# A change to a kernel

A Trainium2 kernel in raw Bass. Each change is traced through the code before it is run; then its result is given, and at the end why.

## The inputs

From the reference program:

~~~python
D_MODEL = 1024
BATCH = 1
SEQ = 512
DEPTH = 1
CHUNK = 64
A_HEADS = 8
A_HEAD_DIM = 64
A_WIDTH = A_HEADS * A_HEAD_DIM
A_LEFT_CHUNKS = 8
A_BAND = (A_LEFT_CHUNKS + 1) * CHUNK
REL_CLIP = 128
B_BLOCK = 128
B_GROUPS = 4
B_WIDTH = D_MODEL // 2
B_GROUP_DIM = B_WIDTH // B_GROUPS
C_WIDTH = D_MODEL // 2
C_BLOCKS = 8
C_BLOCK_DIM = C_WIDTH // C_BLOCKS
CONV_WIDTH = 4
LRU_C = 8.0
N_BRANCH = 3
IN_COLS = 3 * A_WIDTH + 2 * B_WIDTH + 2 * C_WIDTH + N_BRANCH * D_MODEL
N_GROUPS = 4
EXPERTS_PER_GROUP = 4
N_EXPERTS = N_GROUPS * EXPERTS_PER_GROUP
TOP_K = 2
D_EXPERT = D_MODEL // 2
EPS = 1e-6
kernel_name = 'hybrid_streaming_gated_trunk'
~~~

The reference program's inputs, by name, type and shape:

~~~text
x: float32 [1, 512, 1024]
norm1_g: float32 [1, 1024]
w_in: float32 [1, 1024, 6656]
b_gate: float32 [1, 3, 1024]
rel_bias: float32 [1, 8, 257]
sgu_norm_g: float32 [1, 512]
sgu_w: float32 [1, 4, 128, 128]
sgu_b: float32 [1, 4, 128]
conv_w: float32 [1, 4, 512]
conv_b: float32 [1, 512]
rg_wa: float32 [1, 8, 64, 64]
rg_ba: float32 [1, 512]
rg_wx: float32 [1, 8, 64, 64]
rg_bx: float32 [1, 512]
rg_lambda: float32 [1, 512]
w_branch: float32 [1, 3, 512, 1024]
w_out: float32 [1, 1024, 1024]
norm2_g: float32 [1, 1024]
router_grp_w: float32 [1, 1024, 4]
router_grp_b: float32 [1, 4]
router_exp_w: float32 [1, 1024, 16]
router_exp_b: float32 [1, 16]
exp_w_gate: float32 [1, 16, 1024, 512]
exp_w_up: float32 [1, 16, 1024, 512]
exp_w_down: float32 [1, 16, 512, 1024]
final_norm_g: float32 [1024]
~~~

## The kernel

This version passes the check below. Parts that the changes do not touch are left out, as marked.

~~~python
from collections import namedtuple
from contextlib import ExitStack
import concourse.bass as bass
from concourse import mybir
F32 = mybir.dt.float32
F32R = mybir.dt.float32r
BF16 = mybir.dt.bfloat16
I32 = mybir.dt.int32
ALU = mybir.AluOpType
ACT = mybir.ActivationFunctionType
AX = mybir.AxisListType
P = 128
TOK = 512
NT = TOK // P
D = 1024
# ... lines 16 to 18 left out
DH = AW // HEADS
CHUNK = 64
NPAIR = AW // P
# ... lines 22 to 24 left out
NG = 4
EPG = 4
NE = NG * EPG
# ... lines 28 to 34 left out
PER_PAIR = 5
# ... lines 36 to 42 left out
PER_TILE = 12
PAIRED = 14
XR, KK, QQ, UU, XG = range(PER_PAIR)
BRANCH_ORDER = (2, 1, 0)
GROUPS = (((0, 3),), ((1, 3),), ((0, 1), (1, 1)), ((0, 2), (0, 0)), ((1, 2), (1, 0)))
TOGETHER = ((0, 1), (2,), (3, 4))
PER_ATT = len(GROUPS)
# ... lines 50 to 52 left out
    at, out = 0, []
# ... lines 54 to 60 left out
MAX_TILES = NE + OVER
PER_EXPERT = TOK // P
SLOT_TILES = NE * PER_EXPERT
# ... lines 64 to 66 left out
LAST_BLOCKS = (((1, "g", 0, 0), (1, "g", 2, 0))
               + tuple((0, "d", 2 * (r % 2), 512 * (r // 2)) for r in range(4))
               + ((1, "g", 4, 0), (1, "g", 6, 0))
               + tuple((1, "u", 4 * (r % 2), 256 * (r // 2)) for r in range(4))
# ... lines 71 to 78 stand in the diff
    w_out = a["w_out"][0]
    w_g, w_u, w_d = a["exp_w_gate"][0], a["exp_w_up"][0], a["exp_w_down"][0]
    ctx = ExitStack()
    with ctx:
        def sem(name):
            return ctx.enter_context(nc.semaphore(name))
        def psum(name, shape, dt=F32):
            return ctx.enter_context(nc.psum_tensor(name, shape, dt))
        def sb(stack, name, shape, dt=F32):
            return stack.enter_context(nc.sbuf_tensor(name, shape, dt))
        par = sb(ctx, "par", [P, N_PAR])
        chan = sb(ctx, "chan", [P, 8, NPAIR])
        w_first = sb(ctx, "w_first", [P, 2, NT])
        raw = sb(ctx, "raw", [P, 6, 1024])
# ... lines 93 to 96 left out
        stat = sb(ctx, "stat", [P, 8, NT])
        minus_half = sb(ctx, "minus_half", [P, 1])
        slot_idx = sb(ctx, "slot_idx", [P, 2 * NT], I32)
# ... lines 100 to 106 left out
            x0 = sb(s0, "x0", [P, NT, D])
# ... lines 108 to 134 left out
        with ExitStack() as s2:
            x_rows = sb(s2, "x_rows", [P, NT, D])
# ... lines 137 to 141 left out
            xn2 = sb(s2, "xn2", [P, NT, D])
            g2_rows = sb(s2, "g2_rows", [P, D])
            gf_rows = sb(s2, "gf_rows", [P, D])
            xn2T = sb(s2, "xn2T", [P, 2, D])
            quarters = xn2T[:, :, :].rearrange("p a (b n) -> p (a b) n", n=512)
            route = sb(s2, "route", [P, 26, NT * NE])
# ... lines 148 to 151 left out
            block_table = sb(s2, "block_table", [P, 32], I32)
# ... lines 153 to 157 left out
            silu = sb(s2, "silu", [P, DE])
            hid = sb(s2, "hid", [P, DE])
# ... lines 160 to 171 stand in the diff
            return x[:, k:k + PLACED[g], :].rearrange("p k n -> p (k n)")
        with ExitStack() as s3:
            sb(s3, "pad_a3", [P, AREA_A])
            raw_mg = sb(s3, "raw_mg", [P, 8, 1024])
# ... lines 176 to 190 left out
            return gate_buf[:, 3, :] if k % 2 == 0 else macc[:, 0, :]
# ... lines 192 to 198 stand in the diff
            "hi_act lo_pool lo_dve w_used taken "
            "ident_done consts_pool consts_dve zero_done zeros_stored "
# ... lines 201 to 205 left out
            "gate_ready wb_taken macc_done mg_hi_done mg_done x_again x2_ps x2_done x2g_done x2_sq x2_stat x2_rstd xn2_done "
            "tile0_where turned_ps turned_done logits_ps picked counts_ps routed "
# ... lines 208 to 219 stand in the diff
        odd_buf = [raw[:, n, :] for n in (5, 0, 1, 2, 3)] + [raw_mg[:, n, :] for n in range(7)]
        EVEN, ODD = (even_buf, even_in), (odd_buf, odd_in)
        def raw_buf(b):
            return raw[:, b % RAW_MIX, :] if b < B_EXP else even_buf[b - B_EXP]
        def landed(eng, b):
            if b < B_EXP:
                eng.wait_ge(raw_in[b % RAW_MIX], 16 * (b // RAW_MIX + 1))
# ... lines 227 to 241 stand in the diff
            (bufs, sems), count = (at.here, at.here_count) if r < PER_TILE else (at.then, at.then_count)
            return bufs[r % PER_TILE], sems[r % PER_TILE], count
# ... lines 244 to 256 left out
        def split_hi_loop(at, r):
            buf, landed_in, count = place(at, r)
# ... lines 259 to 275 left out
        def gate_steps(r):
            first = PER_ATT * (NPAIR - 1)
            return [first + r] if r < 6 else [first + 6, first + 7] if r == 6 else []
        block = ctx.enter_context(nc.Block())
        @block.sync
        def _(sp):
# ... lines 282 to 290 left out
            def tile_source(e, before, r):
                if r < 4:
                    return rows2(w_g[e], 2 * r, 0)
                if r < 8:
# ... lines 295 to 301 stand in the diff
                load(B_SV + kp, rows2(w_in, 2 * kp, SV0), 2)
# ... lines 303 to 325 left out
            for j in range(NPAIR):
                for r, c0 in enumerate((XR0, K0, Q0, U0, XG0)):
# ... lines 328 to 334 stand in the diff
                    sp.dma_start(x_rows[:, :, :], a["x"][0].rearrange("(t p) n -> p t n", p=P))\
# ... lines 336 to 345 left out
            for r in range(8):
                if r == 3:
                    sp.wait_ge(S["w_used"], B_OUT)
# ... lines 349 to 366 stand in the diff
                sp.wait_ge(S["xT_ps"], turned)
                sp.dma_start(dst, slots[bass.ds(block * P, P), :]).then_inc(landed_in, 16)
# ... lines 369 to 373 left out
            def load_tile(i, places, tiles_back, e, before, next_block=None):
                for r in range(PER_TILE):
# ... lines 376 to 380 left out
                    lo_wait_loop(sp, i, r - tiles_back * PER_TILE)
                    load_block(places, r, tile_source(e, before, r))
            sp.sem_inc(S["x_even_in"], 16)
            sp.wait_ge(S["scattered"], 16 * 2 * NT)
            load_rows(PER_EXPERT, x_odd, S["x_odd_in"], 1)
            for r in range(8, PER_TILE):
# ... lines 387 to 393 stand in the diff
                if r < 8:
# ... lines 395 to 401 left out
            n_stop = sp.value_load(tile_table[0:1, 0:1], min_val=NE - PAIRED, max_val=MAX_TILES - PAIRED)
            with sp.Fori(1, n_stop) as n:
                e = sp.value_load(tile_table[0:1, bass.ds(n + PAIRED, 1)], min_val=0, max_val=NE - 1)
                before = sp.value_load(tile_table[0:1, bass.ds(n + (PAIRED - 1), 1)], min_val=0, max_val=NE - 1)
                block = sp.value_load(block_table[0:1, bass.ds(n + (PAIRED + 1), 1)], min_val=0,
                                      max_val=SLOT_TILES - 1)
                load_tile(n + (PAIRED - 1), EVEN, 1, e, before, block)
            last = sp.value_load(tile_table[0:1, bass.ds(n_stop + PAIRED, 1)], min_val=0, max_val=NE - 1)
            before = sp.value_load(tile_table[0:1, bass.ds(n_stop + (PAIRED - 1), 1)], min_val=0, max_val=NE - 1)
            for s, (e, what, k0, c0) in enumerate(LAST_BLOCKS):
                lo_wait_loop(sp, n_stop + (PAIRED - 1), s - PER_TILE)
                expert = (before, last)[e]
                if what == "u":
                    sp.dma_start(even_buf[s % PER_TILE].rearrange("p (k n) -> p k n", k=4),
                                 w_u[expert, k0 * P:(k0 + 4) * P, c0:c0 + 256].rearrange("(k p) n -> p k n", p=P))\
# ... lines 417 to 427 stand in the diff
            pool.memset(minus_half[:, :], -0.5).then_inc(S["consts_pool"], 1)
# ... lines 429 to 431 left out
            pool.wait_ge(S["consts_pool"], 1)
# ... lines 433 to 462 left out
            for r, (base, pattern) in enumerate((
# ... lines 464 to 470 left out
                pool.iota(route[:, 19 + r, 0:n], pattern=pattern, base=base, channel_multiplier=0,
                          allow_small_or_imprecise_dtypes=True)\
                    .then_inc(S["consts_pool"], 1)
            pool.iota(count_row[:, :], pattern=[[1, P]], base=1, channel_multiplier=0,
# ... lines 475 to 485 stand in the diff
            def x2_power(t):
# ... lines 487 to 489 left out
            def scatter(t):
                if t == 0:
                    pool.wait_ge(S["zeros_stored"], 16 * (SLOT_TILES + 1))
                pool.wait_ge(S["xn2_done"], t + 1)
                pool.wait_ge(S["routed"], t + 1)
                for k in range(2):
                    pool.indirect_dma_start(
                        slots, bass.IndirectOffsetOnAxis(ap=slot_idx[:, 2 * t + k:2 * t + k + 1], axis=0),
                        xn2[:, t, :], None).then_inc(S["scattered"], 16)
            x2_power(0)
            for t in range(1, NT):
# ... lines 501 to 513 stand in the diff
                        info, bass.IndirectOffsetOnAxis(ap=info_idx[:, 0, 2 * t + k:2 * t + k + 1], axis=0),
# ... lines 515 to 579 stand in the diff
# ... lines 580 to 787 left out
            def silu_part(used):
                act.wait_ge(S["w_used"], used)
                act.activation(silu[:, :], ps[:, 0, :], ACT.Silu).then_inc(S["silu_done"], 1)
            def hT_hi_part(n):
                act.wait_ge(S["hT_ps"], n)
                act.activation(hT_hi[:, :, :].rearrange("p k n -> p (k n)"), ps[:, 2, :], ACT.Copy)\
                   .then_inc(S["hT_hi_done"], 1)
            def y_part(used, at, block):
# ... lines 796 to 804 stand in the diff
                act.activation(tile0_part(xT_hi, g), ps[:, 5 + g, 0:P * PLACED[g]], ACT.Copy)\
                   .then_inc(S["xT0_hi_done"], 1)
                if g == 1:
                    act.wait_ge(S["exp_in"], 2)
                    act.activation(route[:, 4, 0:4 * NG], route[:, 3, 0:4 * NG], ACT.Exp)\
                       .then_inc(S["exp_done"], 1)
                    act.activation(route[:, 12, :], route[:, 10, :], ACT.Exp).then_inc(S["exp_done"], 1)
                    act.activation(att[:, 0, 0:1], minus_half[:, :], ACT.Silu)
            act.sem_inc(S["xT_hi_done"], 1)
            for r in range(1, 8):
# ... lines 815 to 818 left out
                else:
                    split_hi_loop(at_odd(0), r + AHEAD - 8)
                if r == 4:
# ... lines 822 to 831 stand in the diff
                    if r == 4:
                        hT_hi_part(i)
                    if r == 6 and block is None:
# ... lines 835 to 847 stand in the diff
            tiles = n_stop + PAIRED
            with act.Fori(2, PAIRED // 2) as q:
# ... lines 850 to 853 left out
            def hT_hi_half(h):
                act.wait_ge(S["hT_ps"], tiles + h)
                act.activation(hT_hi[:, 2 * h:2 * h + 2, :].rearrange("p k n -> p (k n)"), ps[:, 2 + h, 0:2 * P], ACT.Copy)\
                   .then_inc(S["hT_hi_done"], 1)
            at = at_last(n_stop)
            hT_hi_part(at.i)
            for s in range(1, PER_TILE + 1):
# ... lines 861 to 894 stand in the diff
               .then_inc(S["z_norm"], 1)
        @block.tensor
        def _(pe):
# ... lines 898 to 1182 left out
            def tile(at, hi=xT_hi, lo=xT_lo):
                i = at.i
                for r in range(PER_TILE):
                    if r == 0:
                        pe.wait_ge(S["xT_done"], i + 1)
                        pe.wait_ge(S["silu_done"], i)
                    if r == 4:
                        turn_h(i)
                    if r == 8:
                        turn_x(at.x, at.x_in, at.x_count)
                        pe.wait_ge(S["hT_done"], i)
                    lo_wait_loop(pe, i, r)
                    slot = (8 + r) % HI_SLOTS
                    if r < 8:
                        expert_block(slot, r // 4, 2 * (r % 4), KD, hi, lo)
                    else:
                        expert_block(slot, 5 + (r - 8) // 2, 2 * (r % 2), DE // P, hT_hi, hT_lo)
# ... lines 1200 to 1227 left out
            for s, (e, what, k0, c0) in enumerate(LAST_BLOCKS):
# ... lines 1229 to 1234 left out
                else:
# ... lines 1236 to 1242 stand in the diff
                    expert_block(slot, 5 + c0 // 512, k0, DE // P, hT_hi, hT_lo)
# ... lines 1244 to 1248 left out
        def _(dve):
            chained = [0]
            def link(ins):
                chained[0] += 1
                ins.then_inc(S["dve_chain"], 1)
                dve.wait_ge(S["dve_chain"], chained[0])
# ... lines 1255 to 1406 left out
            def c_out(j):
                dve.wait_ge(S["taken"], pair_block(j, XG) + 1)
                dve.tensor_tensor(gx[:, :], gx[:, :], conv[:, :], ALU.mult).then_inc(S["c_mid"], 1)
            def b_out(j):
                dve.wait_ge(S["mix_ps"], j + 1)
                dve.wait_ge(S["u_done"], j + 1)
                link(dve.tensor_tensor(rgate[:, :].rearrange("p (n t) -> p n t", n=NT),
                                       ps[:, 2, :].rearrange("p (n t) -> p n t", n=NT),
                                       sgu_b_sb[:, j, :].unsqueeze(1).to_broadcast([P, NT, P]), ALU.add))
                dve.tensor_tensor(gu[:, :], gu[:, :], rgate[:, :], ALU.mult).then_inc(S["b_mid"], 1)
            def lo_parts(j):
# ... lines 1418 to 1421 left out
                dve.tensor_tensor(br_lo[:, 1, j, :], gu[:, :], br_hi[:, 1, j, :].bitcast(F32), ALU.subtract)\
# ... lines 1423 to 1430 stand in the diff
                    if r == UU and j > 0:
                        if j > 1:
                            a_out_lo(j - 2)
# ... lines 1434 to 1439 stand in the diff
                            convolve(j, step)
# ... lines 1441 to 1468 left out
            def mg_lo_part(k):
                dve.wait_ge(S["mg_hi_done"], k + 1)
                dve.scalar_tensor_tensor(out=mg_lo[:, k, :], in0=macc_of(k), scalar=0.5,
                                         in1=mg_hi[:, k, :].bitcast(F32), op0=ALU.mult, op1=ALU.subtract)\
                   .then_inc(S["mg_done"], 1)
# ... lines 1474 to 1486 stand in the diff
                        for c in range(2):
# ... lines 1488 to 1493 left out
            dve.wait_ge(S["w_used"], B_OUT + 4)
            def row(n, *shape):
                size = 1
                for x in shape:
                    size *= x
                flat = route[:, n:n + 2, :].rearrange("p a b -> p (a b)")[:, 0:size] if size > NT * NE \
                    else route[:, n, 0:size]
                if len(shape) == 2:
                    return flat.rearrange("p (a b) -> p a b", a=shape[0])
                return flat
            def spread(x, *shape):
                return x.unsqueeze(2).to_broadcast([P, *shape])
            def four(n):
                return route[:, 2, NT * n:NT * (n + 1)]
# ... lines 1508 to 1582 left out
            def last_tile_rows():
                for n in range(2):
                    link(dve.tensor_tensor(last_rows[:, n:n + 1], last_rows[:, n:n + 1], last_rows[:, 2:3], ALU.max))
                    dve.tensor_scalar(last_rows[:, n:n + 1], last_rows[:, n:n + 1], float(P), float(n * P),
                                      ALU.mult, ALU.add)
            def info_rows():
                at = info_idx[:, 0, :]
                dve.tensor_scalar(at, slot_idx[:, :], P - 1, 6, ALU.bitwise_and, ALU.logical_shift_left)
# ... lines 1591 to 1624 stand in the diff
                              g2_col.unsqueeze(2).to_broadcast([P, KD, NG + NE]), ALU.mult)\
# ... lines 1626 to 1670 left out
            for g in range(3):
# ... lines 1672 to 1674 left out
                dve.tensor_tensor(tile0_part(xT_lo, g), ps[:, 5 + g, 0:P * PLACED[g]],
# ... lines 1676 to 1694 stand in the diff
                    split_lo_loop(at, r + AHEAD)
                    if r == 5:
                        hT_lo_part(i)
                    if r == 8:
                        dve.wait_ge(S["hT_ps"], i)
                        hidden(loop_block(i, 8), i + 1)
                    if r == 9:
                        xT_lo_part(i + 2)
# ... lines 1703 to 1707 left out
# ... lines 1708 to 1718 stand in the diff
            with dve.Fori(1, n_stop) as n:
                tile(at_last(n))
            def hidden_half(h):
                at = slice(256 * h, 256 * (h + 1))
                dve.wait_ge(S["w_used"], loop_block(tiles, 2 * h - 2))
# ... lines 1724 to 1726 left out
                dve.wait_ge(S["hT_hi_done"], tiles + h)
# ... lines 1728 to 1732 left out
            for s in range(PER_TILE + 1):
# ... lines 1734 to 1736 left out
                if s == 9:
                    dve.wait_ge(S["hT_ps"], at.i)
                    dve.wait_ge(S["silu_done"], tiles)
                    hidden_half(0)
# ... lines 1741 to 1755 stand in the diff
                dve.scalar_tensor_tensor(out=z_home[:, at], in0=ps[:, 5 + c, :], scalar=last_info[:, 1:2].bitcast(F32),
                                         in1=z_home[:, at], op0=ALU.mult, op1=ALU.add).then_inc(S["z_sum"], 1)
            def z_weigh(c):
                at = slice(512 * c, 512 * (c + 1))
# ... lines 1760 to 1785 stand in the diff
# ... lines 1786 to 1799 left out
~~~

## The check

Each version is built for the chip and then run in the instruction-level simulator with its race detector on. The run must end, and the outputs must be finite and agree with the reference within bounds. A version can fail by a data race, a semaphore race, a deadlock, NaN or inf, wrong values, a read of memory that it has not written, or a refusal by the build. The simulator fills memory that was never written with NaN and refuses most reads of bytes that still belong to an earlier tile.

## Change 1, to the kernel above

~~~diff
--- before.py
+++ after.py
@@ -71,8 +71,8 @@
                + tuple((1, "d", 2 * (r // 2), 512 * (r % 2)) for r in range(4)))
 def build(nc, a, out):
     slots = nc.dram_tensor("slots", [SLOT_TILES * P, D], F32, kind="Internal").ap()
-    acc = nc.dram_tensor("acc", [TOK + P, D], F32, kind="Internal").ap()
-    info = nc.dram_tensor("info", [P * SLOT_TILES, 2], I32, kind="Internal").ap()
+    last_x = nc.dram_tensor("last_x", [P, D], F32, kind="Internal").ap()
+    info = nc.dram_tensor("info", [P * SLOT_TILES, 4], I32, kind="Internal").ap()
     toep = nc.dram_tensor("toep", [HEADS, 3 * P], F32, kind="Internal").ap()
     w_in = a["w_in"][0]
     w_branch = a["w_branch"][0]
@@ -160,12 +160,12 @@
             y_tile = sb(s2, "y_tile", [P, D])
             raw_c = sb(s2, "raw_c", [P, 4, 1024])
             count_row = sb(s2, "count_row", [P, P])
-            slot_info = sb(s2, "slot_info", [P, SLOT_TILES, 2], I32)
-            pick_info = sb(s2, "pick_info", [P, NT, 2, 2], I32)
+            slot_info = sb(s2, "slot_info", [P, SLOT_TILES, 4], I32)
+            pick_info = sb(s2, "pick_info", [P, NT, 2, 4], I32)
             info_idx = sb(s2, "info_idx", [P, 2, 2 * NT], I32)
-            tokens = sb(s2, "tokens", [P, 1], I32)
             out_rows = sb(s2, "out_rows", [P, NT], I32)
-            last_info = sb(s2, "last_info", [P, 2], I32)
+            last_places = sb(s2, "last_places", [P, NT], I32)
+            last_info = sb(s2, "last_info", [P, 4], I32)
         g2_col = route[:, 24, 40:40 + KD]
         def tile0_part(x, g):
             k = sum(PLACED[:g])
@@ -192,7 +192,7 @@
         def probs_of(n):
             return probs_third[:, :] if n % 3 == 2 else probs[:, n % 3, :]
         info_words = slot_info[:, :, :].rearrange("p b n -> p (b n)")
-        y_home, z_home, y_weighed, z_weighed = xn2[:, 2, :], xn2[:, 3, :], raw_mg[:, 1, :], raw_mg[:, 0, :]
+        y_home, z_home, z_weighed = xn2[:, 2, :], xn2[:, 3, :], raw_mg[:, 0, :]
         ps = psum("ps", [P, 8, 512])
         S = {n: sem(n) for n in (
             "g1_spread ones_done x0_sq_done x0_stat x0_rstd x0_norm x0_turned xn_hi_done xn_done "
@@ -208,12 +208,13 @@
             "xT0_ps xT0_hi_done xT0_done "
             "exp_in exp_done scattered tab "
             "x_even_in x_odd_in xT_ps xT_hi_done xT_done silu_done hid_done hT_ps hT_hi_done hT_done "
-            "acc_in info_filled weighed info_out info_in tokens_in y_act y_added z_in "
-            "y_sq y_stat y_rstd y_weighed y_norm_act y_norm_dve z_sum z_weighed z_norm out_rows_in y_out z_out pool_chain dve_chain").split()}
+            "info_filled info_out info_in y_act y_stored last_x_out last_info_in z_in early_in "
+            "y_sq y_stat y_rstd y_norm z_sum z_weighed z_norm y_out dve_chain").split()}
         raw_in = [sem(f"raw_in{s}") for s in range(RAW_MIX)]
         even_in = [sem(f"even_in{s}") for s in range(PER_TILE)]
         odd_in = [sem(f"odd_in{s}") for s in range(PER_TILE)]
-        rows_in = [sem(f"rows_in{s}") for s in range(NT)]
+        x0_in = [sem(f"x0_in{s}") for s in range(NT)]
+        rows_in = [sem(f"rows_in{t}") for t in range(NT)]
         even_buf = ([raw_a[:, n, :] for n in range(3)] + [raw_c[:, n, :] for n in range(4)] + [raw[:, 4, :]]
                     + [raw_mg[:, 7, :], macc[:, :, :].rearrange("p a n -> p (a n)")]
                     + [xn2T[:, n, :] for n in range(2)])
@@ -227,15 +228,17 @@
             else:
                 eng.wait_ge(even_in[b - B_EXP], 16)
         x_even, x_odd = (xn2[:, n, :] for n in range(2))
-        At = namedtuple("At", "i here here_count then then_count x x_in x_count")
+        At = namedtuple("At", "i here here_count then then_count x x_in x_count y_count")
         def at_even(q):
-            return At(2 * q, EVEN, 16 * q + 16, ODD, 16 * q + 16, x_odd, S["x_odd_in"], 16 * q + 16)
+            return At(2 * q, EVEN, 16 * q + 16, ODD, 16 * q + 16, x_odd, S["x_odd_in"], 16 * q + 16,
+                      32 * q)
         def at_odd(q):
-            return At(2 * q + 1, ODD, 16 * q + 16, EVEN, 16 * q + 32, x_even, S["x_even_in"], 16 * q + 32)
+            return At(2 * q + 1, ODD, 16 * q + 16, EVEN, 16 * q + 32, x_even, S["x_even_in"], 16 * q + 32,
+                      32 * q + 16)
         def at_last(n):
             count = 16 * (PAIRED // 2)
             return At(n + (PAIRED - 1), EVEN, n * 16 + count, EVEN, n * 16 + (count + 16),
-                      x_even, S["x_even_in"], n * 16 + (count + 16))
+                      x_even, S["x_even_in"], n * 16 + (count + 16), n * 16 + 16 * (PAIRED - 1))
         def loop_block(i, r):
             return i * PER_TILE + (B_EXP + 8 + r - PER_TILE)
         def place(at, r):
@@ -295,7 +298,7 @@
                     return rows2(w_u[e], 2 * (r - 4), 0)
                 return rows2(w_d[before], 2 * (r % 2), 512 * ((r - 8) // 2))
             for t in range(NT):
-                sp.dma_start(x0[:, t, :], a["x"][0, t * P:(t + 1) * P, :]).then_inc(rows_in[t], 16)
+                sp.dma_start(x0[:, t, :], a["x"][0, t * P:(t + 1) * P, :]).then_inc(x0_in[t], 16)
                 if t == 0:
                     load(B_SV, rows2(w_in, 0, SV0), 2)
             for kp in range(1, 4):
@@ -328,7 +331,7 @@
                     load(pair_block(j, r), cols(c0 + j * P), KD)
                 for n in range(j * SLOT_TILES // NPAIR, (j + 1) * SLOT_TILES // NPAIR):
                     sp.dma_start(slots[n * P:(n + 1) * P, :], raw[:, 4, :]).then_inc(S["zeros_stored"], 16)
-            sp.dma_start(acc[TOK:TOK + P, :], raw[:, 4, :]).then_inc(S["zeros_stored"], 16)
+            sp.dma_start(last_x, raw[:, 4, :]).then_inc(S["zeros_stored"], 16)
             for m in range(NPAIR):
                 if m == 2:
                     sp.wait_ge(S["a_ready"], NPAIR)
@@ -349,18 +352,10 @@
                 if r == 7:
                     sp.wait_ge(S["mg_done"], KD)
                 load_block(EVEN, r, tile_source(0, 0, r))
-            def store_x2(half, t0, t1):
-                at = slice(512 * half, 512 * (half + 1))
-                sp.wait_ge(S["x2_done"], NT * half + t1)
-                sp.dma_start(acc[t0 * P:t1 * P, at].rearrange("(t p) n -> p t n", p=P), x_rows[:, t0:t1, at])\
-                  .then_inc(S["acc_in"], 16)
             for r in range(8):
                 if 1 <= r <= RAW_MIX:
                     lo_wait(sp, B_EXP - RAW_MIX + r - 1)
                 if r == RAW_MIX + 1:
-                    store_x2(0, 0, NT)
-                    for t in range(NT - 1):
-                        store_x2(1, t, t + 1)
                     sp.wait_ge(S["w_used"], B_EXP)
                 load_block(ODD, r, tile_source(1, 0, r))
             def load_rows(block, dst, landed_in, turned):
@@ -387,7 +382,6 @@
                 load_block(ODD, r, tile_source(1, 0, r))
                 sp.sem_inc(even_in[r], 16)
             load_rows(2 * PER_EXPERT, x_even, S["x_even_in"], 1)
-            store_x2(1, NT - 1, NT)
             for r in range(PER_TILE):
                 if r == 8:
                     rows_after(2, EVEN)
@@ -417,11 +411,7 @@
                       .then_inc(even_in[s % PER_TILE], 16)
                 else:
                     load_block(EVEN, s % PER_TILE, rows2((w_g if what == "g" else w_d)[expert], k0, c0))
-            sp.wait_ge(S["y_added"], n_stop * 16 + 16 * (PAIRED - 1))
-            for t in range(NT):
-                sp.dma_start(x_rows[:, t, :], acc[t * P:(t + 1) * P, :]).then_inc(rows_in[t], 16)
-            sp.wait_ge(S["y_out"], 16 * NT)
-            sp.wait_ge(S["z_out"], 16)
+            sp.wait_ge(S["y_out"], 16 * (NT + 1))
         @block.gpsimd
         def _(pool):
             pool.memset(ident[:, :], 0.0).then_inc(S["ident_done"], 1)
@@ -475,11 +465,12 @@
                       allow_small_or_imprecise_dtypes=True).then_inc(S["consts_pool"], 1)
             pool.iota(slot_info[:, :, 0], pattern=[[0, SLOT_TILES]], base=TOK, channel_multiplier=1)\
                 .then_inc(S["consts_pool"], 1)
-            pool.memset(slot_info[:, :, 1], 0).then_inc(S["consts_pool"], 1)
+            pool.memset(slot_info[:, :, 1:4], 0).then_inc(S["consts_pool"], 1)
+            pool.memset(pick_info[:, :, :, 3], 0).then_inc(S["consts_pool"], 1)
             for t in range(NT):
                 pool.iota(pick_info[:, t, :, 0], pattern=[[0, 2]], base=t * P, channel_multiplier=1)\
                     .then_inc(S["consts_pool"], 1)
-            pool.wait_ge(S["consts_pool"], 17)
+            pool.wait_ge(S["consts_pool"], 18)
             pool.dma_start(info.rearrange("(p b) n -> p (b n)", p=P), info_words).then_inc(S["info_filled"], 16)
             for b in range(B_OUT + AHEAD + 1, B_EXP):
                 split_lo(pool, b)
@@ -501,13 +492,12 @@
                 x2_power(t)
                 scatter(t - 1)
             scatter(NT - 1)
-            chained = [0]
-            def link(ins):
-                chained[0] += 1
-                ins.then_inc(S["pool_chain"], 1)
-                pool.wait_ge(S["pool_chain"], chained[0])
+            for k in range(2):
+                pool.tensor_copy(pick_info[:, :, k, 2], slot_idx[:, :].rearrange("p (t k) -> p t k", k=2)[:, :, 1 - k])\
+                    .then_inc(S["consts_pool"], 1)
             pool.wait_ge(S["info_filled"], 16)
-            pool.wait_ge(S["weighed"], 2)
+            pool.wait_ge(S["consts_pool"], 20)
+            pool.wait_ge(S["routed"], NT + 1)
             for t in range(NT):
                 for k in range(2):
                     pool.indirect_dma_start(
@@ -515,65 +505,63 @@
                         pick_info[:, t, k, :], None).then_inc(S["info_out"], 16)
             pool.wait_ge(S["info_out"], 16 * 2 * NT)
             pool.dma_start(info_words, info.rearrange("(p b) n -> p (b n)", p=P)).then_inc(S["info_in"], 16)
-            pool.wait_ge(S["info_in"], 16)
-            def add_result(j, block, rows=y_home):
-                if j is not first:
-                    pool.wait_ge(S["y_added"], j * 16)
-                pool.tensor_copy(tokens[:, :], info_words[:, bass.ds(block * 2, 1)]).then_inc(S["tokens_in"], 1)
-                pool.wait_ge(S["acc_in"], 16 * (NT + 1))
-                pool.wait_ge(S["tokens_in"], j + 1)
-                pool.wait_ge(S["y_act"], j + 1)
-                pool.indirect_dma_start(acc, bass.IndirectOffsetOnAxis(ap=tokens[:, 0:1], axis=0), rows, None,
-                                        compute_op=ALU.add).then_inc(S["y_added"], 16)
-            def block_of(i):
-                return pool.value_load(block_table[0:1, bass.ds(i + 1, 1)], min_val=0, max_val=SLOT_TILES - 1)
-            first = 0
-            add_result(first, 0)
-            add_result(1, PER_EXPERT)
+            pool.wait_ge(S["routed"], NT + 2)
+            for t in range(NT):
+                pool.indirect_dma_start(last_x, bass.IndirectOffsetOnAxis(ap=last_places[:, t:t + 1], axis=0),
+                                        x_rows[:, t, :], None, bounds_check=P - 1, oob_is_err=False)\
+                    .then_inc(S["last_x_out"], 16)
+            pool.wait_ge(S["last_x_out"], 16 * NT)
+            pool.wait_ge(S["scattered"], 16 * 2 * NT)
+            pool.dma_start(z_home, last_x).then_inc(S["z_in"], 16)
             pool.wait_ge(S["tab"], 1)
             n_stop = pool.value_load(tile_table[0:1, 0:1], min_val=NE - PAIRED, max_val=MAX_TILES - PAIRED)
-            with pool.Fori(2, n_stop + (PAIRED - 2)) as j:
-                add_result(j, block_of(j))
-            last_block = block_of(n_stop + (PAIRED - 1))
-            add_result(n_stop + (PAIRED - 2), block_of(n_stop + (PAIRED - 2)), y_tile[:, :])
-            pool.wait_ge(S["y_added"], n_stop * 16 + 16 * (PAIRED - 1))
-            link(pool.tensor_copy(last_info[:, :], info_words[:, bass.ds(last_block * 2, 2)]))
-            pool.indirect_dma_start(z_home, None, acc, bass.IndirectOffsetOnAxis(ap=last_info[:, 0:1], axis=0))\
-                .then_inc(S["z_in"], 16)
-            def y_power(t):
-                pool.wait_ge(S["y_stat"], t + 1)
-                pool.tensor_tensor(stat[:, 7, t:t + 1], stat[:, 6, t:t + 1], minus_half[:, :], ALU.pow)\
-                    .then_inc(S["y_rstd"], 1)
+            last_block = pool.value_load(block_table[0:1, bass.ds(n_stop + PAIRED, 1)], min_val=0,
+                                         max_val=SLOT_TILES - 1)
+            pool.wait_ge(S["info_in"], 16)
+            pool.tensor_copy(last_info[:, :], info_words[:, bass.ds(last_block * 4, 4)])\
+                .then_inc(S["last_info_in"], 1)
+            def add_picked(rows, idx, landed_in):
+                pool.indirect_dma_start(rows, None, slots, bass.IndirectOffsetOnAxis(ap=idx, axis=0),
+                                        compute_op=ALU.add).then_inc(landed_in, 16)
+            pool.wait_ge(S["routed"], NT + 3)
+            pool.wait_ge(S["hT_hi_done"], n_stop + (PAIRED - 1))
+            pool.wait_ge(S["y_stored"], n_stop * 16 + 16 * (PAIRED - 1))
+            for t in range(NT):
+                add_picked(x_rows[:, t, :], slot_idx[:, 2 * t:2 * t + 1], S["early_in"])
+            pool.wait_ge(S["z_in"], 16)
+            pool.wait_ge(S["last_info_in"], 1)
+            pool.wait_ge(S["y_stored"], n_stop * 16 + 16 * PAIRED)
+            add_picked(z_home, last_info[:, 2:3], S["z_in"])
+            pool.wait_ge(S["early_in"], 16 * NT)
+            for t in range(NT):
+                add_picked(x_rows[:, t, :], slot_idx[:, 2 * t + 1:2 * t + 2], rows_in[t])
+            def power(n):
+                at, mean = (stat[:, 7, n:n + 1], stat[:, 6, n:n + 1]) if n < NT else (stat[:, 4, 3:4], stat[:, 4, 2:3])
+                pool.wait_ge(S["y_stat"], n + 1)
+                pool.tensor_tensor(at, mean, minus_half[:, :], ALU.pow).then_inc(S["y_rstd"], 1)
             def rows_out(t):
-                if t == 0:
-                    pool.wait_ge(S["y_norm_act"], 1)
-                else:
-                    pool.wait_ge(S["y_norm_dve"], t)
+                pool.wait_ge(S["y_norm"], t + 1)
                 pool.indirect_dma_start(out[0], bass.IndirectOffsetOnAxis(ap=out_rows[:, t:t + 1], axis=0),
-                                        x_rows[:, t, :] if t else y_weighed, None,
+                                        x_rows[:, t, :], None,
                                         bounds_check=TOK - 1, oob_is_err=False).then_inc(S["y_out"], 16)
-            pool.wait_ge(S["out_rows_in"], 1)
-            pool.wait_ge(rows_in[0], 32)
-            pool.tensor_tensor(y_weighed, x_rows[:, 0, :], gf_rows[:, :], ALU.mult).then_inc(S["y_weighed"], 1)
-            y_power(0)
-            y_power(1)
+            power(0)
+            power(1)
+            power(2)
             rows_out(0)
-            y_power(2)
+            power(3)
             rows_out(1)
-            y_power(3)
+            power(NT)
             rows_out(2)
-            pool.wait_ge(S["y_stat"], NT + 1)
-            pool.tensor_tensor(stat[:, 4, 3:4], stat[:, 4, 2:3], minus_half[:, :], ALU.pow).then_inc(S["y_rstd"], 1)
-            rows_out(3)
             pool.wait_ge(S["z_norm"], 2)
             pool.indirect_dma_start(out[0], bass.IndirectOffsetOnAxis(ap=last_info[:, 0:1], axis=0), z_weighed, None,
-                                    bounds_check=TOK - 1, oob_is_err=False).then_inc(S["z_out"], 16)
+                                    bounds_check=TOK - 1, oob_is_err=False).then_inc(S["y_out"], 16)
+            rows_out(3)
         @block.scalar
         def _(act):
             act.dma_start(g1_row[:, :], a["norm1_g"][0:1, :]).then_inc(S["g1_in"], 16)
             act.dma_start(probs[0:HEADS, 0, 0:2 * CLIP + 1], a["rel_bias"][0]).then_inc(S["relb_in"], 16)
             def x_square(t):
-                act.wait_ge(rows_in[t], 16)
+                act.wait_ge(x0_in[t], 16)
                 if t > 0:
                     act.wait_ge(S["x0_sq_done"], t)
                 act.activation(x0_sq[:, :], x0[:, t, :], ACT.Square, accum_out=stat[:, 0, t:t + 1])\
@@ -796,9 +784,13 @@
                 n = at.i
                 act.wait_ge(S["w_used"], used)
                 act.wait_ge(S["info_in"], 16)
-                act.wait_ge(S["tokens_in"], n)
+                act.wait_ge(S["y_stored"], at.y_count)
                 act.activation(y_home, ps[:, 5:7, :].rearrange("p a n -> p (a n)"), ACT.Copy,
-                               scale=info_words[:, bass.ds(block * 2 + 1, 1)].bitcast(F32)).then_inc(S["y_act"], 1)
+                               scale=info_words[:, bass.ds(block * 4 + 1, 1)].bitcast(F32)).then_inc(S["y_act"], 1)
+                act.wait_ge(S["y_act"], n + 1)
+                act.dma_start(slots[bass.ds(block * P, P), :], y_home).then_inc(S["y_stored"], 16)
+            act.sem_inc(S["y_stored"], 16)
+            act.sem_inc(S["y_act"], 1)
             split_hi(B_EXP + AHEAD)
             for g in range(3):
                 act.wait_ge(S["xT0_ps"], g + 1)
@@ -822,10 +814,13 @@
                     silu_part(B_EXP + 4)
                 if r == 6:
                     xT_hi_part(2, first_hi)
-            def tile(at, block=None, tile_index=None):
+            FIRST, SECOND = 1, 2
+            def tile(at, block=None, tile_index=None, count=None):
                 i = at.i
                 for r in range(PER_TILE):
                     split_hi_loop(at, r + AHEAD + 1)
+                    if r == 2 and count == SECOND:
+                        y_part(loop_block(1, PER_TILE), at_odd(0), 0)
                     if r == 3:
                         act.wait_ge(S["hid_done"], i)
                         silu_part(loop_block(i, 4))
@@ -835,13 +830,14 @@
                         block = block_of(tile_index)
                     if r == 8:
                         xT_hi_part(i + 2)
-                y_part(loop_block(i, PER_TILE), at, block)
+                if count != FIRST:
+                    y_part(loop_block(i, PER_TILE), at, block)
             def block_of(tile_index):
                 return act.value_load(block_table[0:1, bass.ds(tile_index + 1, 1)], min_val=0,
                                       max_val=SLOT_TILES - 1)
             split_hi_loop(at_odd(0), AHEAD)
-            tile(at_odd(0), 0)
-            tile(at_even(1), PER_EXPERT)
+            tile(at_odd(0), 0, count=FIRST)
+            tile(at_even(1), PER_EXPERT, count=SECOND)
             tile(at_odd(1), 2 * PER_EXPERT)
             act.wait_ge(S["tab"], 1)
             n_stop = act.value_load(tile_table[0:1, 0:1], min_val=NE - PAIRED, max_val=MAX_TILES - PAIRED)
@@ -861,34 +857,32 @@
                 split_hi_loop(at, s + AHEAD)
                 if s == 6:
                     before_block = block_of(n_stop + (PAIRED - 2))
-                    act.wait_ge(S["w_used"], loop_block(at.i, 6))
-                    act.activation(y_tile[:, :], ps[:, 5:7, :].rearrange("p a n -> p (a n)"), ACT.Copy,
-                                   scale=info_words[:, bass.ds(before_block * 2 + 1, 1)].bitcast(F32))\
-                       .then_inc(S["y_act"], 1)
+                    y_part(loop_block(at.i, 6), at, before_block)
                 if s == 8:
                     act.wait_ge(S["hid_done"], at.i)
                     silu_part(loop_block(at.i, 8))
                 if s == 10:
                     hT_hi_half(0)
+            squares = [0]
+            def square(junk, x, total):
+                if squares[0]:
+                    act.wait_ge(S["y_sq"], squares[0])
+                act.activation(junk, x, ACT.Square, accum_out=total).then_inc(S["y_sq"], 1)
+                squares[0] += 1
             def y_square(t):
-                act.wait_ge(rows_in[t], 32)
-                if t > 0:
-                    act.wait_ge(S["y_sq"], t)
-                act.activation(y_tile[:, :], x_rows[:, t, :], ACT.Square, accum_out=stat[:, 6, t:t + 1])\
-                   .then_inc(S["y_sq"], 1)
+                act.wait_ge(rows_in[t], 16)
+                square(y_tile[:, :], x_rows[:, t, :], stat[:, 6, t:t + 1])
+            def z_square(c):
+                at = slice(512 * c, 512 * (c + 1))
+                act.wait_ge(S["z_sum"], c + 1)
+                square(y_tile[:, at], z_home[:, at], stat[:, 4, c:c + 1])
             hT_hi_half(1)
             y_square(0)
             y_square(1)
-            act.wait_ge(S["y_weighed"], 1)
-            act.wait_ge(S["y_rstd"], 1)
-            act.activation(y_weighed, y_weighed, ACT.Copy, scale=stat[:, 7, 0:1]).then_inc(S["y_norm_act"], 1)
             y_square(2)
+            z_square(0)
             y_square(3)
-            act.wait_ge(S["y_sq"], NT)
-            for c in range(2):
-                act.wait_ge(S["z_sum"], c + 1)
-                act.activation(y_tile[:, 512 * c:512 * (c + 1)], z_home[:, 512 * c:512 * (c + 1)], ACT.Square,
-                               accum_out=stat[:, 4, c:c + 1]).then_inc(S["y_sq"], 1)
+            z_square(1)
             act.wait_ge(S["z_weighed"], 1)
             act.wait_ge(S["y_rstd"], NT + 1)
             act.activation(z_weighed[:, 0:512], z_weighed[:, 0:512], ACT.Copy, scale=stat[:, 4, 3:4])\
@@ -1236,7 +1230,7 @@
                     if s == 2:
                         pe.wait_ge(S["hT_done"], i)
                     if s == PER_TILE:
-                        pe.wait_ge(S["y_act"], i)
+                        pe.wait_ge(S["y_act"], tiles)
                         pe.wait_ge(S["hT_done"], tiles)
                     if s == PER_TILE + 2:
                         pe.wait_ge(S["hT_done"], tiles + 1)
@@ -1423,8 +1417,6 @@
                    .then_inc(S["b_ready"], 1)
             for j in range(NPAIR):
                 for r in range(PER_PAIR):
-                    if r == XR and j > 0:
-                        c_out(j - 1)
                     if r == QQ:
                         for step in range(2, CONV + 1):
                             convolve(j, step)
@@ -1434,6 +1426,7 @@
                     if j > 0:
                         attention(PER_PAIR * (j - 1) + r)
                     if r == XR and j > 0:
+                        c_out(j - 1)
                         b_out(j - 1)
                     if r == KK:
                         for step in range(2):
@@ -1474,13 +1467,13 @@
             for m in range(NPAIR):
                 for r in range(PER_OUT):
                     if m == 0:
-                        if r == 0:
-                            c_out(NPAIR - 1)
-                            b_out(NPAIR - 1)
                         if r in (3, 7):
                             a_out_lo(NPAIR - 2 if r == 3 else NPAIR - 1)
                         for step in gate_steps(r):
                             attention(step)
+                        if r == 0:
+                            c_out(NPAIR - 1)
+                            b_out(NPAIR - 1)
                         if r == 1:
                             lo_parts(NPAIR - 1)
                     if r % 3 == 0 and r > 0:
@@ -1591,34 +1584,60 @@
                 link(dve.tensor_scalar(info_idx[:, 1, :], slot_idx[:, :], 7, None, ALU.logical_shift_right))
                 link(dve.tensor_tensor(at, at, info_idx[:, 1, :], ALU.bitwise_or))
             in_last = route[:, 2, NT * 6:NT * 8].rearrange("p (t k) -> p t k", k=2)
-            def rows_to_store():
-                link(dve.tensor_scalar(in_last, top_slot[:, :, 0:2], last_rows[:, 0:1], None, ALU.is_gt))
-                link(dve.scalar_tensor_tensor(out=in_last, in0=top_slot[:, :, 0:2], scalar=last_rows[:, 1:2], in1=in_last,
+            place_last = route[:, 2, NT * 11:NT * 13].rearrange("p (t k) -> p t k", k=2)
+            def last_rows_out():
+                both = top_slot[:, :, 0:2]
+                link(dve.tensor_scalar(in_last, both, last_rows[:, 0:1], None, ALU.is_gt))
+                link(dve.scalar_tensor_tensor(out=in_last, in0=both, scalar=last_rows[:, 1:2], in1=in_last,
                                               op0=ALU.is_le, op1=ALU.mult))
-                link(dve.tensor_tensor(four(8), in_last[:, :, 0], in_last[:, :, 1], ALU.add))
+                link(dve.scalar_tensor_tensor(out=place_last, in0=both, scalar=last_rows[:, 0:1], in1=in_last,
+                                              op0=ALU.subtract, op1=ALU.mult))
+                link(dve.tensor_reduce(four(8), in_last, AX.X, ALU.add))
+                link(dve.tensor_reduce(four(9), place_last, AX.X, ALU.add))
                 dve.scalar_tensor_tensor(out=out_rows[:, :], in0=four(8), scalar=float(TOK), in1=pick_info[:, :, 0, 0],
-                                         op0=ALU.mult, op1=ALU.add).then_inc(S["out_rows_in"], 1)
+                                         op0=ALU.mult, op1=ALU.add)
+                link(dve.scalar_tensor_tensor(out=four(9), in0=four(8), scalar=-float(P + 1), in1=four(9),
+                                              op0=ALU.mult, op1=ALU.add))
+                dve.tensor_scalar(last_places[:, :], four(9), float(P), None, ALU.add).then_inc(S["routed"], 1)
+            at_first, at_second = top_slot[:, :, 1], top_slot[:, :, 0]
+            swap, apart, before_rows = four(13), four(14), four(15)
+            def gather_order(before):
+                dve.tensor_scalar(before_rows[:, 0:1], block_table[:, bass.ds(before, 1)], float(P), None, ALU.mult)
+                link(dve.tensor_scalar(before_rows[:, 1:2], block_table[:, bass.ds(before, 1)], float(P), float(P),
+                                       ALU.mult, ALU.add))
+                link(dve.tensor_scalar(swap, at_first, before_rows[:, 0:1], None, ALU.is_gt))
+                link(dve.scalar_tensor_tensor(out=swap, in0=at_first, scalar=before_rows[:, 1:2], in1=swap,
+                                              op0=ALU.is_le, op1=ALU.mult))
+                link(dve.tensor_tensor(apart, at_second, at_first, ALU.subtract))
+                link(dve.tensor_tensor(apart, apart, swap, ALU.mult))
+                dve.wait_ge(S["scattered"], 16 * 2 * NT)
+                idx = slot_idx[:, :].rearrange("p (t k) -> p t k", k=2)
+                dve.scalar_tensor_tensor(out=idx[:, :, 0], in0=at_first, scalar=-1.0, in1=apart,
+                                         op0=ALU.add, op1=ALU.add)
+                dve.scalar_tensor_tensor(out=idx[:, :, 1], in0=at_second, scalar=-1.0, in1=apart,
+                                         op0=ALU.add, op1=ALU.subtract).then_inc(S["routed"], 1)
             def shares_in():
                 for n, (x, best, c, at) in enumerate(((logs[:, :, 0:NG], g_max, NG, 3),
                                                       (masked, e_max, NE, 10))):
                     dve.tensor_tensor(row(at, NT, c), x, spread(best, NT, c), ALU.subtract)\
                        .then_inc(S["exp_in"], 1)
-            share, mine = row(12, NT, NE), row(17, NT, NE)
+            share = row(12, NT, NE)
+            mine = route[:, 17:19, :].rearrange("p a b -> p (a b)").rearrange("p (t k e) -> p t k e", t=NT, k=2)
+            w_both = w_first[:, :, :].rearrange("p k t -> p t k")
             total, g_sum = four(3), four(4)
-            def share_of(k):
-                if k == 0:
-                    dve.wait_ge(S["exp_done"], 2)
-                    link(dve.tensor_reduce(g_sum, row(4, NT, NG), AX.X, ALU.add))
-                link(dve.tensor_tensor(mine, where, spread(top_slot[:, :, k], NT, NE), ALU.is_equal))
-                link(dve.tensor_tensor(mine, mine, share, ALU.mult))
-                link(dve.tensor_reduce(w_first[:, k, :], mine, AX.X, ALU.add))
+            def share_of_picks():
+                dve.wait_ge(S["exp_done"], 2)
+                dve.tensor_reduce(g_sum, row(4, NT, NG), AX.X, ALU.add)
+                link(dve.tensor_tensor(mine, where.unsqueeze(2).to_broadcast([P, NT, 2, NE]),
+                                       top_slot[:, :, 0:2].unsqueeze(3).to_broadcast([P, NT, 2, NE]), ALU.is_equal))
+                link(dve.tensor_tensor(mine, mine, share.unsqueeze(2).to_broadcast([P, NT, 2, NE]), ALU.mult))
+                link(dve.tensor_reduce(w_both, mine, AX.X, ALU.add))
             def combine_weights():
-                link(dve.tensor_tensor(total, w_first[:, 0, :], w_first[:, 1, :], ALU.add))
+                link(dve.tensor_reduce(total, w_both, AX.X, ALU.add))
                 link(dve.tensor_tensor(total, total, g_sum, ALU.mult))
                 link(dve.reciprocal(total, total))
-                for k in range(2):
-                    dve.tensor_tensor(pick_info[:, :, k, 1].bitcast(F32), w_first[:, k, :], total, ALU.mult)\
-                       .then_inc(S["weighed"], 1)
+                dve.tensor_tensor(pick_info[:, :, :, 1].bitcast(F32), w_both, spread(total, NT, 2), ALU.mult)\
+                   .then_inc(S["routed"], 1)
             x2_add(0, 0)
             dve.wait_ge(S["route_in"], 48)
             dve.tensor_tensor(router_w[:, :, :], router_w[:, :, :],
@@ -1676,19 +1695,19 @@
                                   tile0_part(xT_hi, g).bitcast(F32), ALU.subtract).then_inc(S["xT0_done"], 1)
                 if g == 0:
                     shares_in()
+                if g == 1:
+                    info_rows()
             dve.sem_inc(S["xT_done"], 1)
             for r in range(3, 8):
                 split_lo(dve, B_EXP + r)
             overflow_count()
-            info_rows()
-            share_of(0)
-            share_of(1)
-            combine_weights()
+            share_of_picks()
             for r in range(AHEAD):
                 split_lo_loop(at_odd(0), r)
                 if r == 0:
                     xT_lo_part(2, first_hi, first_lo)
             hidden(B_EXP + 8, 1)
+            combine_weights()
             def tile(at):
                 i = at.i
                 for r in range(PER_TILE):
@@ -1708,11 +1727,12 @@
             tile(at_odd(1))
             last_tile_rows()
             tile(at_even(2))
-            rows_to_store()
+            last_rows_out()
             tile(at_odd(2))
             dve.wait_ge(S["tab"], 1)
             n_stop = dve.value_load(tile_table[0:1, 0:1], min_val=NE - PAIRED, max_val=MAX_TILES - PAIRED)
             tiles = n_stop + PAIRED
+            gather_order(n_stop + (PAIRED - 1))
             with dve.Fori(3, PAIRED // 2) as q:
                 tile(at_even(q))
                 tile(at_odd(q))
@@ -1741,15 +1761,15 @@
                 if s == 10:
                     hT_lo_half(0)
                     hidden_half(1)
-            def y_mean(t):
-                dve.wait_ge(S["y_sq"], t + 1)
+            def y_mean(t, squared):
+                dve.wait_ge(S["y_sq"], squared)
                 dve.tensor_scalar(stat[:, 6, t:t + 1], stat[:, 6, t:t + 1], 1.0 / D, EPS, ALU.mult, ALU.add)\
                    .then_inc(S["y_stat"], 1)
             def y_normed(t):
                 dve.wait_ge(S["y_rstd"], t + 1)
                 dve.scalar_tensor_tensor(out=x_rows[:, t, :], in0=x_rows[:, t, :], scalar=stat[:, 7, t:t + 1],
                                          in1=gf_rows[:, :], op0=ALU.mult, op1=ALU.mult)\
-                   .then_inc(S["y_norm_dve"], 1)
+                   .then_inc(S["y_norm"], 1)
             def z_sum(c):
                 at = slice(512 * c, 512 * (c + 1))
                 dve.wait_ge(S["w_used"], loop_block(tiles, 3 + c))
@@ -1760,26 +1780,27 @@
                 dve.wait_ge(S["z_sum"], c + 1)
                 dve.tensor_tensor(z_weighed[:, at], z_home[:, at], gf_rows[:, at], ALU.mult)\
                    .then_inc(S["z_weighed"], 1)
-            y_mean(0)
-            y_mean(1)
+            y_mean(0, 1)
+            y_normed(0)
+            y_mean(1, 2)
+            dve.wait_ge(S["z_in"], 32)
+            z_sum(0)
+            z_sum(1)
+            y_mean(2, 3)
             y_normed(1)
-            dve.wait_ge(S["z_in"], 16)
-            z_sum(0)
             z_weigh(0)
-            y_mean(2)
-            y_normed(2)
-            z_sum(1)
+            y_mean(3, 5)
             z_weigh(1)
-            y_mean(3)
-            y_normed(3)
             dve.wait_ge(S["y_sq"], NT + 2)
             link(dve.tensor_tensor(stat[:, 4, 2:3], stat[:, 4, 0:1], stat[:, 4, 1:2], ALU.add))
             dve.tensor_scalar(stat[:, 4, 2:3], stat[:, 4, 2:3], 1.0 / D, EPS, ALU.mult, ALU.add)\
                .then_inc(S["y_stat"], 1)
+            y_normed(2)
             dve.wait_ge(S["y_rstd"], NT + 1)
             dve.wait_ge(S["z_weighed"], 2)
             dve.tensor_scalar(z_weighed[:, 512:], z_weighed[:, 512:], stat[:, 4, 3:4], None, ALU.mult)\
                .then_inc(S["z_norm"], 1)
+            y_normed(3)
 _INS = ("x", "norm1_g", "w_in", "b_gate", "rel_bias", "sgu_norm_g", "sgu_w", "sgu_b", "conv_w", "conv_b",
         "rg_wa", "rg_ba", "rg_wx", "rg_bx", "rg_lambda", "w_branch", "w_out", "norm2_g", "router_grp_w",
         "router_grp_b", "router_exp_w", "router_exp_b", "exp_w_gate", "exp_w_up", "exp_w_down", "final_norm_g")
~~~

### Trace

1. Diff by hunk.
- DRAM: `acc` goes, `last_x` [128,1024] comes, `info` rows become 4 words.
- SBUF: `slot_info` and `pick_info` widen, `tokens` goes, `last_places` comes, `last_info` becomes [P,4].
- `y_weighed` the buffer goes. Semaphores are renamed; `x0_in` splits from `rows_in`.
- `At` gains `y_count`.
- SP: x0 loads use `x0_in`, `last_x` is zeroed, `store_x2` goes, the tail waits 16*(NT+1).
- Pool: constant count 17 to 18, partner slots copied, `last_x` scattered, gathers with add replace scatter-add, new tail.
- ACT: `y_part` stores to `slots`, first y is delayed, new tail of squares.
- PE: the last wait is `y_act >= tiles`.
- DVE: `c_out` moves, `last_rows_out`, `gather_order`, fused shares, new tail.

2. Does y counting agree? At entry ACT does `act.sem_inc(S["y_stored"], 16)` and `act.sem_inc(S["y_act"], 1)`. `y_count`: at_odd(0) 16, at_even(1) 32, at_odd(1) 48, at_last(n) 16n+208, so 16*i throughout. First `y_part` (i=1) sees 16, makes `y_act` 2, waits for 2, stores, and reaches 32. The second (i=2) waits 32. A middle one, i=7, waits 112. The last (i=n_stop+13) leaves y_act = n_stop+14 = `tiles`, which is what PE awaits, and y_stored = 16*n_stop+224. Pool's waits 16*n_stop+208 and 16*n_stop+224 mean all but the last stored y, then all. Each store is awaited before the next, so no partial DMA counts mix.

3. Does the delayed first y expose banks 5 and 6? `tile(at_odd(0), 0, count=FIRST)` skips it; the SECOND tile does it at r=2, before `hT_hi_part(2)` at r=4. PE writes bank 5 again at r=8 after `pe.wait_ge(S["hT_done"], i)`. DVE's `hT_done` depends on `hT_hi_done`, later on ACT's strict FIFO than the read. The awaited count `loop_block(1,12)` is B_EXP+20, the end of tile 1. The order holds.

4. Can the info chain deadlock? At that r=2, ACT needs `info_in`; Pool needs `routed >= NT+1`, incremented by `combine_weights`, which DVE runs after `hidden(B_EXP + 8, 1)` and before its first `tile`. That hidden needs the first silu, which ACT issues before any tile. `info_rows` is earlier on DVE and ends in `link`. No cycle. `routed` then becomes NT+2 in `last_rows_out` and NT+3 in `gather_order`, in DVE order. Pool issues info_in before waiting NT+2, so DVE can reach tile 4.

5. Constants: one memset added gives 18; two `tensor_copy` give 20, awaited before the scatters. `memset(slot_info[:, :, 1:4], 0)` and the memset of word 3 leave no unwritten word: word 0 by iota, 1 by DVE, 2 by Pool copy. Row index `(slot & 127) << 6 | slot >> 7` matches 64 blocks per partition.

6. `last_places`: in the last tile, (1..128) - 129 + 128 = 0..127; outside it, 128, dropped by `bounds_check=P - 1`. Unnamed rows of `last_x` are zero: Pool waited `zeros_stored` to SLOT_TILES+1. Later gathers overwrite x_rows only after `last_x_out >= 16*NT`. `z_home` is xn2's row 3, a scatter source; `scattered` is awaited before the load.

7. Can the early gather meet the store of the tile before last? `before` is n_stop+13, and ACT uses `block_of(n_stop + 12)`, table entry n_stop+13: the same block. If the first pick lies in it, `apart` turns idx 0 into the second pick, which belongs to another expert; if the second lies there it stays idx 1. So the early reads avoid that block. The idx 1 gather follows the full `y_stored` wait and `early_in >= 16*NT`, as the Trainium skill's DMA page requires for an accumulate beside another access to the same bytes. A pick in the last block reads the old x row, but that token's `out_rows` is at least TOK and is dropped.

8. `slot_idx` is rewritten by DVE. Its earlier readers are the x scatters (`scattered` awaited inside `gather_order`) and the partner copies and pick_info writes. The copies precede info_in, which ACT awaited in tiles DVE has already followed. Pool's gathers wait NT+3. `block_table` is read on all partitions; its fill stands in left-out lines and is not guessed at.

9. z: the partner index is `last_info[:, 2:3]`. Padding slots hold 0 there, so row 0 of `slots` is read: written and finite. Their token is at least TOK, hence not stored. `z_in` is 16 from the load, awaited, then 32. DVE waits 32, which also covers `last_info`, as Pool awaited its copy first.

10. Tail order. ACT squares: y0, y1, y2, z0, y3, z1, counts 1 to 6; `y_mean(3, 5)` and NT+2 match. DVE: mean 0, normed 0 (rstd 1), mean 1, z sums, mean 2, normed 1 (rstd 2), mean 3, z mean, normed 2, z_norm, normed 3. Pool: powers 0, 1, 2, out 0, power 3, out 1, power 4, out 2, z, out 3. Power 2 needs y_stat 3, which DVE reaches needing only y_rstd 1; out 1 needs y_norm 2; power 4 needs y_stat 5, made before normed 2. z_square(0) needs z_sum 1, ahead of mean 3 on DVE. No ring. Five outputs meet SP's 80.

11. `y_tile` is now only square junk; every square waits for the previous one. `y_normed(t)` follows the square through y_rstd.

12. Shares: `mine` takes route rows 17 and 18, 128 words = 4*2*16. Operands have three free dims with zero steps; the reduces stay fp32. Any other uses of row 18 and of four(9) to four(15) would lie in left-out lines. `g_sum` is unlinked, but linked DVE operations separate it from its reader.

13. Removed waits: `store_x2` held SP on `x2_done` before loading raw_mg slots 1 and 2; `w_used >= B_EXP` remains, and slot 0 is loaded at r=5 without x2_done. Earlier owners of those bytes are not printed. Nothing printed still waits on a removed semaphore.

14. `c_out(j-1)` now follows `attention(5(j-1))`. A cycle would need ACT or PE to await c_mid before serving that step; those lines are left out. In the pair loop `b_out` already stood after that step, and conv is rewritten only from KK on.

15. SBUF grows by under 1 KiB per partition; the total cannot be formed. The early gathers from `slots` during the last store are the riskiest access, closed by `swap` and `apart` in `gather_order`. The remaining doubts are unprinted: route row 18 and the moved `c_out`. No fault follows from the printed lines, so the forecast is a pass.

Verdict before the run: it passes the check (chance of passing: 77 in 100).

### Result

The version failed with a data race.

~~~text
RaceCondition: Single-core race (core 0)
READ(slot_idx) without proper synchronization with prior op WRITE(slot_idx) which is DVE instruction #384, but this READ is only synchronized with DVE instructions through #383.
Prior Instruction I-6806 : DVE TensorScalarPtr wait:S[dve_chain]>=168 out=[dt.int32@slot_idx_set+6:[[8, 128], [1, 2]]] in=[dt.float32@route_set+880:[[1664, 128], [1, 2]], -1] op0=AluOpType.add reverse0=False op1=AluOpType.bypass reverse1=False apply_transpose=False is_tensor_scalar_addr=False is_scalar_tensor_tensor=False is_tensor_tensor_scan=False negate_second_output=False  update:S[routed]++1
Current Instruction I-6817 : DVE TensorScalarPtr out=[dt.int32@info_idx_set:[[16, 128], [1, 8]]] in=[dt.int32@slot_idx_set:[[8, 128], [1, 8]], 127, 6] op0=AluOpType.bitwise_and reverse0=False op1=AluOpType.logical_shift_left reverse1=False apply_transpose=False is_tensor_scalar_addr=False is_scalar_tensor_tensor=False is_tensor_tensor_scan=False negate_second_output=False 
~~~

## Trying a fix

The prior instruction, I-6806, is DVE #384: it writes `slot_idx` words 6 and 7, the picks of t = 3, and raises `routed`. I-6817 is the first `tensor_scalar` of `info_rows`; it reads all 8 words, but DVE has waited only through its own #383. A `link` waits on `dve_chain`, and the last slot write raises `routed` instead, so program order alone stands between them. The change moved `info_rows()` from behind `overflow_count()` to the `g == 1` step. Likely, linked work in the left-out body of `overflow_count` used to supply the wait. A repair must make DVE see the fourth slot write before this read. `wait_ge(S["routed"], NT)` inside `info_rows` names that write and keeps the early place. `gather_order` only overwrites `slot_idx`, after `scattered`, so it needs no such wait.

~~~diff
--- before.py
+++ after.py
@@ -1580,4 +1580,5 @@
                                       ALU.mult, ALU.add)
             def info_rows():
+                dve.wait_ge(S["routed"], NT)
                 at = info_idx[:, 0, :]
                 dve.tensor_scalar(at, slot_idx[:, :], P - 1, 6, ALU.bitwise_and, ALU.logical_shift_left)
~~~

Pool's `scatter(t)` waits `t + 1`, so `routed` reaches NT with I-6806, which DVE has already issued; the wait cannot deadlock. Later increments come from DVE after the wait, hence no semaphore race, and no count or space changes. The second read in `info_rows` follows the same wait. A fault hidden so far may still show in any unprinted users of route row 18, the broadcast shares or the new tail, so the forecast is a cautious pass. Chance of passing: 77 in 100.

The patched version passed the check.

The pass confirms that a wait on the fourth `routed` increment before the first read cures the race; the patched version was not run on a chip. The early place of `info_rows` is kept, and DVE waits there only for its own slot writes. The run does not test the guess that `overflow_count` supplied the order before; that body is left out, and the g = 2 step, which came before it, likely supplied that order already. No other printed place needs the same wait.

## Why change 1 failed

The deciding rule is that a VectorE read of what the same engine wrote needs a wait or an explicit drain in between. The Trainium skill's VectorE page says the DRAIN after every DVE op does not make it safe, though one intervening DVE op removed the staleness it measured. The g = 1 `xT_lo` subtract intervenes, so likely only the checker objects. Before, the g = 2 step likely protected the read: ACT awaits `exp_in` 2 before its third `xT0_hi_done`, which DVE likely awaits.

The trace in hindsight. Step 8 listed the readers of `slot_idx` as the x scatters, the partner copies and the `pick_info` writes. It left out `info_rows`, and `pick_info` writes do not read `slot_idx`. It studied only the later rewrite, not the first read after the first write. Step 1 did not record the move at all. Step 4 met it, saying "`info_rows` is earlier on DVE and ends in `link`", and tested only for deadlock; a link at the end orders nothing before the first read.

The printed code showed the danger: Pool's `scatter` waits `S["routed"], t + 1` before using `slot_idx`, so `routed` is the signal for those writes. The new place under g = 1, ahead of the g = 2 step, was also printed. So step 15 was wrong to say that no fault follows from the printed lines.

Step 10 said DVE reaches `y_stat` 3 needing only `y_rstd` 1; it also waits for `z_in` 32 and for the `w_used` counts of both `z_sum` calls, though no ring results. Step 13 said that slot 0 of `raw_mg` was loaded at r=5 without `x2_done`, but `RAW_MIX` is not printed. The zeros kept in `raw[:, 4, :]` while blocks land in `raw[:, b % RAW_MIX, :]`, and the waits for `1 <= r <= RAW_MIX` over `raw` slots 0 to 3, point to `RAW_MIX` = 4, so `store_x2` likely stood before the r=5 load and held slot 0 as well.

To carry over. When a block moves earlier on VectorE, find for each operand it reads the semaphore its writer increments, and check that a wait on it, a wait on an increment by a later compute instruction of the same engine, a chain through another engine, or an explicit drain, still precedes the first read. A `link` after the read, or program order alone, does not satisfy this race check.
